# A change to a kernel

A Trainium2 kernel in raw Bass. Each change is traced through the code before it is run; then its result is given, and at the end why.

## The inputs

From the reference program:

~~~python
D_MODEL = 1024
BATCH = 1
SEQ = 256
DEPTH = 1
EPS = 1e-6
GRID_W = 64
D_MIX = D_MODEL
GLA_HEADS = 4
GLA_DK = 64
GLA_DV = 128
GLA_KEY_WIDTH = GLA_HEADS * GLA_DK
GLA_WIDTH = GLA_HEADS * GLA_DV
GLA_GATE_RANK = 16
GLA_GATE_NORM = 16.0
GLA_CHUNK = 64
ATT_HEADS = 8
ATT_KV_HEADS = 2
ATT_HEAD_DIM = 64
ATT_WIDTH = ATT_HEADS * ATT_HEAD_DIM
ATT_KV_WIDTH = ATT_KV_HEADS * ATT_HEAD_DIM
Q_BLOCK = 128
ROPE_THETA = 10000.0
N_GROUPS = 8
EXPERTS_PER_GROUP = 8
N_EXPERTS = N_GROUPS * EXPERTS_PER_GROUP
TOP_K = 2
D_EXPERT = 512
MOE_BLOCK = 128
IN_SIZES = (GLA_KEY_WIDTH, GLA_KEY_WIDTH, GLA_WIDTH, GLA_WIDTH,
            GLA_GATE_RANK, GLA_GATE_RANK,
            ATT_WIDTH, ATT_KV_WIDTH, ATT_KV_WIDTH)
D_IN = 2336
N_MEM = 256
NORM_EPS = 1e-6
NEG_INF = -1e30
MIX_WIDTH = D_MODEL
MOBA_WIDTH = MIX_WIDTH // 2
RET_WIDTH = MIX_WIDTH - MOBA_WIDTH
MOBA_HEAD_DIM = 64
MOBA_HEADS = MOBA_WIDTH // MOBA_HEAD_DIM
MOBA_BLOCK = 256
MOBA_TOPK = 3
MOBA_Q_BLOCK = 32
def setup_inputs(seed=0):
    out = dict(first_inputs(seed))
    for name, value in second_inputs(seed + 1).items():
        if name != "x":
            out[name + "_2"] = value
    return out
def setup_inputs(seed=0):
    import zlib
    import numpy as np
    out = dict(_drawn_inputs(seed))
    spreads = {}
    factors = {'gla_up_fwd_bias': 2.936,
     'gla_out_gain': 3.78,
     'q_norm_gain': 2.859,
     'k_norm_gain': 2.768,
     'b_group': 4.863,
     'b_expert': 5.897,
     'att_out_gain': 4.025,
     'norm2_gain': 2.816}
    for name, (base, spread) in spreads.items():
        noise = np.random.default_rng([zlib.crc32(name.encode()), seed]).standard_normal(out[name].shape)
        drawn = base * np.exp(spread * noise) if base else spread * noise
        out[name] = __import__('jax').numpy.asarray(drawn.astype(out[name].dtype))
    for name, factor in factors.items():
        out[name] = (out[name] * factor).astype(out[name].dtype)
    return out
~~~

## The kernel

This version passes the check below. Parts that the changes do not touch are left out, as marked.

~~~python
from contextlib import ExitStack
import numpy as np
import concourse.bass as bass
from concourse import mybir
F32 = mybir.dt.float32
I32 = mybir.dt.int32
ALU = mybir.AluOpType
ACT = mybir.ActivationFunctionType
AX = mybir.AxisListType
P = 128
SEQ, D = 256, 1024
TT = SEQ // P
KD = D // P
EPS = 1e-6
GLA_H, GLA_DK, GLA_DV, GLA_CHUNK, GLA_RANK = 4, 64, 128, 64, 16
GATE_NORM = 16.0
GQA_H, GQA_KV, HD = 8, 2, 64
NG, EPG, NE, F_EXP = 8, 8, 64, 512
# ... lines 19 to 27 left out
MOBA_H, RET_H, RET_DK, RET_DV = 8, 4, 64, 128
CROSS_H, CROSS_D = 4, 256
D_FF = 2816
KF = D_FF // P
# ... lines 32 to 36 left out
DOWN_UNITS = [4, 4, 4, 4, 4, 2]
RING, SLOT = 6, 4096
TOK = 32
BATCH = 4
NB = NE // BATCH
# ... lines 42 to 46 left out
PRE_UNITS = 8
# ... lines 48 to 51 left out
def shape_constants():
# ... lines 53 to 61 left out
    cols = {
# ... lines 63 to 67 left out
        "slot": np.tile(np.arange(TOK), (P, 1)),
# ... lines 69 to 83 left out
    at, n = {}, 0
    for name, a in cols.items():
        at[name] = (n, n + a.shape[1])
# ... lines 87 to 110 left out
def build(nc, t_in, consts, out):
    c1_at, c2_at = consts["c1_at"], consts["c2_at"]
    with ExitStack() as ctx:
# ... lines 114 to 116 left out
        for signal, stages in (
                ("ss", "n1 mm att n2 fin pm om+pc oc+pf of"),
                ("rstd", "n1 mm gqa att n2 fin pm ret om+pc oc+pf of"),
                ("n", "mix mix2 pc cmix pf"),
                ("tp", "n1 mm mix n2 pm mix2 pc cmix pf"),
                ("Ta", "n1 mm mix n2 pm mix2 pc cmix pf"),
                ("Tv", "n1 mm mix n2 pm mix2 pc cmix pf")):
            base = 0
            for group in stages.split():
# ... lines 126 to 132 stand in the diff
            for stage, n in zip("in out in2 out2 cq co".split(), counts):
                if (stage, signal) != ("out", "ev0"):
                    counted[f"{stage}_{signal}"] = ("all_" + signal, base, 1)
                    base += n
        for signal in ("sc", "nm", "exp", "ptp", "PT", "pv"):
            for stage, base in (("gqa", 0), ("moba", 8), ("cross", 14)):
                counted[f"{stage}_{signal}"] = ("attention_" + signal, base, 1)
        for signal, name in (("gs_mm", "sc"), ("gs_tp", "ptp"), ("gs_act", "exp"), ("gs_dve", "PT")):
            counted[signal] = ("attention_" + name, 22, 1)
        for signal, base in (("gu_mm", 0), ("down_mm", 4), ("down_fin", 8)):
            counted[signal] = ("ffn_mm", base, 1)
# ... lines 144 to 152 left out
        def S(name):
            name = counted.get(name, (name,))[0]
            if name not in sems:
                sems[name] = ctx.enter_context(nc.semaphore(name))
            return sems[name]
        def at(name, value):
            _, base, stride = counted.get(name, (name, 0, 1))
            return S(name), base + stride * value
        ring = sb("ring", RING * SLOT)
        x = sb("x", TT * D).rearrange("p (t d) -> p t d", t=TT)
        xn = sb("xn", TT * D).rearrange("p (t d) -> p t d", t=TT)
# ... lines 164 to 172 left out
        row_gain = sb("row_gain", 2 * D).rearrange("p (r d) -> p r d", r=2)
        col_gain = sb("col_gain", 7 * KD).rearrange("p (r k) -> p r k", r=7)
        moe_gain = sb("moe_gain", KD)[:, :]
        stat = sb("stat", 128)
        rounds_i = sb("rounds_i", 1, I32)
        def C1(name, lo=0, hi=None):
            a, b = c1_at[name]
            return c1[:, a + lo:(b if hi is None else a + hi)]
        def C2(name, lo=0, hi=None):
# ... lines 182 to 184 left out
        bank = [ctx.enter_context(nc.psum_tensor(f"bank{i}", [P, 512], F32)) for i in range(8)]
# ... lines 186 to 188 left out
        def slot(g):
            return ring[:, (g % RING) * SLOT:(g % RING + 1) * SLOT]
# ... lines 191 to 266 left out
        in2_scale = stat[:, 112:114]
        mem_junk = aux[:, 1024:3072].rearrange("p (t d) -> p t d", t=TT)
        memT = c2[:, :].rearrange("p (k s) -> p k s", k=KD)
        post_scratch = slot(POST_SCRATCH)
# ... lines 271 to 278 left out
        r_scores = aux[:, 6144:7680].rearrange("p (h c) -> p h c", h=RET_H)
        r_square = post_scratch[:, 2048:3072].rearrange("p (t c) -> p t c", t=TT)
        rope_tmp = xn_flat.rearrange("p (n t c) -> p n t c", n=4, t=TT)
        ret_o = xn_flat[:, 0:1024].rearrange("p (t c) -> p t c", t=TT)
# ... lines 283 to 285 left out
        ffT = big[:, 0:KF * SEQ].rearrange("p (k s) -> p k s", k=KF)
        down_T = 2 * [aux[:, 3072:6144], aux[:, 0:3072]] + [aux[:, 3072:6144], aux[:, 6144:7680]]
        down_S = [post_scratch[:, 1024 * n:1024 * (n + 1)] for n in range(4)] + [c2[:, 0:1024], c2[:, 1024:1536]]
        down_p1 = c2[:, 1536:2048]
        down_V, down_Q, down_R = row_gain[:, 1, 0:512], row_gain[:, 1, 512:1024], big[:, 5632:6144]
        y_gained = post_scratch[:, 0:D]
# ... lines 292 to 297 stand in the diff
        def chunks(w):
            return w.rearrange("(k p) c -> p k c", p=P)
        slot_read = {0: ("in_mm", 2), 1: ("in_mm", 4), 2: ("in_mm", 6), 3: ("in_mm", 8), 4: ("in_mm", 10),
                     6: ("out_mm", TT + 1), 7: ("out_mm", TT + 2)}
        G2 = PRE_UNITS + len(MOE_UNITS)
        post = []
        def cols_unit(w, c, signal, value):
            post.append((chunks(w)[:, :, c:c + 512], lambda s: s.rearrange("p (k c) -> p k c", k=KD), signal, value))
        for u, c in enumerate(IN2_UNITS):
            cols_unit(t_in["w_in_2"][0], c, "in2_mm", 2 * u + 2)
        for u in range(2):
            cols_unit(t_in["w_out_2"][0], 512 * u, "out2_mm", TT + u + 1)
        for u in range(2):
            cols_unit(t_in["w_cq_2"][0], 512 * u, "cq_mm", 2 * u + 2)
        for u in range(2):
            cols_unit(t_in["w_co_2"][0], 512 * u, "co_mm", TT + u + 1)
        for u in range(N_GU):
            w = t_in["w_gate_up_2"][0]
# ... lines 316 to 319 left out
        for n, kn in enumerate(DOWN_UNITS):
            post.append((chunks(t_in["w_down_2"][0])[:, 4 * n:4 * n + kn, :],
                         lambda s, m=kn: s[:, 0:m * D].rearrange("p (k c) -> p k c", k=m), "down_mm", n + 1))
# ... lines 323 to 345 left out
        def post_slot(u):
            return slot(POST_SLOTS[u % POST_RING])
# ... lines 348 to 351 left out
        def _(sp):
            for t in range(TT):
                sp.dma_start(x[:, t, :], x_rows[:, t, :]).then_inc(S(f"x_in{t}"), 16)
            for g, (c, n) in enumerate(IN_UNITS):
                src = chunks(t_in["w_in"][0])[:, :, c:c + n]
                dst = slot(g)[:, 0:KD * n].rearrange("p (k c) -> p k c", k=KD)
                if g == 0:
                    sp.dma_start(dst[:, 0:4, :], src[:, 0:4, :]).then_inc(S("w1_first"), 16)
                    sp.dma_start(dst[:, 4:8, :], src[:, 4:8, :]).then_inc(S("w1_in0"), 16)
                else:
                    sp.dma_start(dst, src).then_inc(S(f"w1_in{g}"), 16)
            for g in range(RING, PRE_UNITS):
                sp.wait_ge(*at(*slot_read[g - RING]))
                u = OUT_G.index(g)
                sp.dma_start(slot(g).rearrange("p (k c) -> p k c", k=KD), chunks(t_in["w_out"][0])[:, :, 512 * u:512 * (u + 1)]
                             ).then_inc(S(f"w1_in{g % RING}"), 16)
            def moe_load(u, expert):
# ... lines 369 to 374 stand in the diff
                sp.wait_ge(*at({"gate": "moe_g", "up": "moe_gu", "down": "moe_d"}[part], n))
            def experts_of(b, u):
                return bass.ds(b * BATCH + MOE_UNITS[u][1], 1)
            rows = chunks(t_in["w_ckv_2"][0])
            def resident(dst, k, n, c, signal):
                sp.dma_start(dst.rearrange("p (k c) -> p k c", k=n), rows[:, k:k + n, c:c + D]).then_inc(S(signal), 16)
            for u in range(RING):
                if PRE_UNITS + u - RING == SCRATCH:
                    sp.wait_ge(*at("gla_o", TT))
                    sp.wait_ge(*at("gqa_pv", len(GQA_PAIRS) * TT))
                    sp.wait_ge(*at("mix_n", TT))
                else:
                    sp.wait_ge(*at(*slot_read[PRE_UNITS + u - RING]))
                moe_load(u, bass.ds(MOE_UNITS[u][1], 1))
                if u == 1:
                    sp.wait_ge(*at("mm_tp", TT))
                    resident(row_gain[:, 0, :], 6, 1, 0, "ckw_in")
                    sp.wait_ge(*at("rest_mm", 2))
                    sp.wait_ge(*at("gqa_qk", 1))
                    resident(c1[:, dead:dead + D], 7, 1, 0, "ckw_in")
                if PRE_UNITS + u - RING == SCRATCH:
                    resident(aux[:, 0:4 * D], 0, 4, D, "cvw_in")
# ... lines 397 to 399 left out
            sp.wait_ge(*at("route_mm", TT))
            sp.wait_ge(*at("n2_n", TT))
            resident(xT_[:, :], 4, 2, D, "cvw_in")
            resident(mix_[:, :], 6, 2, D, "cvw_in")
            sp.wait_ge(*at("picked", TT))
            resident(aux[:, 6144:7168], 0, 1, 0, "ckw_in")
            with sp.Fori(0, NB - 1) as b:
                for u in range(RING, 2 * RING):
                    moe_slot_free(u, b * BATCH)
                    moe_load(u, experts_of(b, u))
                for u in range(RING):
                    moe_slot_free(u, b * BATCH + BATCH)
# ... lines 412 to 425 stand in the diff
                    sp.wait_ge(S("moe_d" if part == "down" else "moe_gu"), rounds * NE + (q + 2 - BATCH))
                else:
                    sp.wait_ge(*at(post[u - POST_RING][2], post[u - POST_RING][3]))
                dst = view(post_slot(u))
                if isinstance(src, tuple):
                    for w in range(2):
                        sp.dma_start(dst[:, :, w, :], src[w]).then_inc(S(f"w2_in{u % POST_RING}"), 16)
                else:
                    h = src.shape[1] // 2
                    sp.dma_start(dst[:, 0:h, :], src[:, 0:h, :]).then_inc(S(f"w2_in{u % POST_RING}"), 16)
                    sp.dma_start(dst[:, h:, :], src[:, h:, :]).then_inc(S(f"w2_in{u % POST_RING}"), 16)
            for n, (t, lo, hi) in enumerate(((0, 0, D), (1, 0, 512), (1, 512, D))):
                sp.wait_ge(*at("ffn_x", n + 1))
                sp.dma_start(out_rows[:, t, lo:hi], x[:, t, lo:hi]).then_inc(S("stored"), 16)
            sp.wait_ge(*at("stored", 16 * 3))
        @block.gpsimd
        def _(pool):
            def load(dst, src, name):
                pool.dma_start(dst, src).then_inc(S(name), 16)
# ... lines 445 to 455 left out
            pool_chain = [0]
            def rstd_tile(name, t, col, width=D):
                rstd(name, 1, width, col + t, t + 1)
            def rstd(name, n, width, col, ready):
                pool.wait_ge(*at(f"{name}_ss", ready))
                pool.tensor_scalar(stat[:, col:col + n], stat[:, col:col + n], 1.0 / width, EPS, ALU.mult,
                                   ALU.add).then_inc(S("pool_chain"), 1)
                pool_chain[0] += 1
                pool.wait_ge(*at("pool_chain", pool_chain[0]))
                pool.tensor_tensor(stat[:, col:col + n], stat[:, col:col + n], C1("neghalf", 0, n),
                                   ALU.pow).then_inc(S(f"{name}_rstd"), 1)
# ... lines 467 to 487 left out
            rstd_tile("att", 1, 2, 512)
            pool.wait_ge(*at("gla_o", TT))
            with nc.allow_non_contiguous_dma(reason="router weights, 72 columns"):
                load(w_route[:, :, 0:NG], chunks(t_in["w_group"][0]), "route_in")
                load(w_route[:, :, NG:], chunks(t_in["w_expert"][0]), "route_in")
            load(b_route[:, 0:NG], t_in["b_group"].to_broadcast([P, NG]), "route_in")
            load(b_route[:, NG:], t_in["b_expert"].to_broadcast([P, NE]), "route_in")
            for t in range(TT):
                rstd_tile("n2", t, 4)
            pool.wait_ge(*at("gate_sum", 1))
            pool.tensor_tensor(r8[4], r8[1], rs[5].unsqueeze(2).to_broadcast([P, TT, EPG]), ALU.mult).then_inc(S("pool_chain"), 1)
            pool_chain[0] += 1
            pool.wait_ge(*at("pool_chain", pool_chain[0]))
            pool.tensor_tensor(gate_of.rearrange("p t (g e) -> p t g e", g=NG), rg[2].unsqueeze(3).to_broadcast([P, TT, NG, EPG]),
                               r8[4].unsqueeze(2).to_broadcast([P, TT, NG, EPG]), ALU.mult).then_inc(S("gates"), 1)
            for t in range(TT):
                rstd_tile("fin", t, 6)
            pool.wait_ge(*at("moe_x", 1))
            load(c2[:, 0:consts["c2"].shape[1]], consts["c2"], "c2_in")
            load(row_gain[:, 0, :], t_in["g_post_mix_2"][0:1, :].to_broadcast([P, D]), "postmix_in")
            for t in range(TT):
                rstd_tile("pm", t, 38)
                pool.wait_ge(*at("pm_rstd", t + 1))
                pool.tensor_tensor(in2_scale[:, t:t + 1], stat[:, 38 + t:39 + t], stat[:, 6 + t:7 + t], ALU.mult
# ... lines 512 to 518 stand in the diff
            pool.wait_ge(*at("om_x", TT))
            load(row_gain[:, 0, :], t_in["g_post_ffn_2"][0:1, :].to_broadcast([P, D]), "postffn_in")
# ... lines 521 to 528 stand in the diff
                if b0 is None:
                    pe.wait_ge(*at(f"{name}_n", t + 1))
                    b0 = 4 + 2 * t
                for k in range(KD):
                    i = pe.transpose(bank[b0 + k // 4][:, (k % 4) * P:(k % 4 + 1) * P],
                                     src[:, t, k * P:(k + 1) * P], ident)
                i.then_inc(S(f"{name}_tp"), 1)
            def keep_clock(n, free):
                for _ in range(n):
                    pe.matmul(bank[free][:, 0:P], xn[:, 0, 0:P], xn[:, 0, 0:P], start=True, stop=True)
# ... lines 539 to 555 left out
            def linear_T(name, g, rhsT, j0=0, tiles=slice(0, SEQ), middle=None, free=None):
                w = post_slot(g).rearrange("p (k c) -> p k c", k=KD)
                lo, hi = tiles.start, tiles.stop
# ... lines 559 to 817 left out
            for u in range(2):
                pe.wait_ge(*at(f"w1_in{OUT_G[u] % RING}", 32))
# ... lines 820 to 841 left out
            pe.matmul(bank[3][:, 0:NE], C1("ones"), picked[:, 0, :], start=True, stop=False).then_inc(S("place_mm"), 1)
# ... lines 843 to 845 left out
            pe.matmul(bank[3][:, 0:NE], C1("before"), picked[:, 1, :], start=False, stop=True).then_inc(S("place_mm"), 1)
            pe.matmul(bank[7][:, 0:NE], C1("ones"), picked[:, 1, :], start=False, stop=True).then_inc(S("total_mm"), 1)
            keep_clock(2, 4)
            pe.wait_ge(*at("n2_n", TT))
            def gather(it, half):
                pe.wait_ge(*at("moe_sel", it + 1))
# ... lines 852 to 860 left out
            with pe.Fori(0, rounds) as c, pe.Fori(0, NB) as b:
                it = c * NB + b
                def arrive(part, q):
                    u = MOE_UNITS.index((part, q))
                    pe.wait_ge(*at(f"moe_in{u % RING}", it * 32 + 16 * (u // RING + 1)))
                def hidden(part, q, dst, signal):
                    arrive(part, q)
                    w = slot(PRE_UNITS + MOE_UNITS.index((part, q))).rearrange("p (k c) -> p k c", k=KD)
                    for k in range(KD):
                        if (part, q, k) == ("gate", 0, 4):
                            pe.wait_ge(*at("moe_xg_v", it + 1))
                        for j in range(4):
                            i = pe.matmul(dst[TOK * j:TOK * (j + 1), 0:P], xg[:, k, TOK * q:TOK * (q + 1)],
# ... lines 874 to 876 left out
                def memory_rows(q):
                    t, keys = q % 2, q // 2
                    weights, n, c = (ck_weights, CK_COLS, P + t * CK_COLS) if keys else (cv_weights, CV_COLS, t * CV_COLS)
                    if q == 0:
                        pe.wait_ge(*at("cvw_in", 48))
                        pe.wait_ge(*at("moe_v_ev", it + 1))
# ... lines 883 to 886 left out
                                      weights[k][:, bass.ds(b * n, n)], start=(k == 0), stop=(k == KD - 1))
                def down(q):
                    arrive("down", q)
                    w = slot(PRE_UNITS + MOE_UNITS.index(("down", q))).rearrange("p (k c) -> p k c", k=4)
                    pe.wait_ge(*at("moe_hT", it * BATCH + q + 1))
                    if q >= 2:
# ... lines 893 to 898 stand in the diff
                                          start=(k == 0), stop=(k == 3), tile_position=(0, TOK * m))
                    i.then_inc(S("moe_d"), 1)
                pe.wait_ge(*at("moe_xg_a", it + 1))
                for q in range(BATCH):
                    if q < 2:
                        pe.wait_ge(*at("moe_xadd", it * 4 + 1 + q))
                    hidden("gate", q, bank[q % 2], "moe_g")
                    if q == 0:
                        pe.wait_ge(*at("moe_selg", it + 1))
# ... lines 908 to 910 left out
                        pe.wait_ge(*at("moe_selT", it + 1))
                    if q == 2:
                        memory_rows(2)
                    if q == 3:
                        pe.wait_ge(*at("moe_xadd", it * 4 + 4))
                        gather(it + 1, 0)
# ... lines 917 to 924 left out
                for n in range(4):
                    t, half = n // 2, n % 2
                    if n < 2:
                        pe.wait_ge(*at("moe_y_a", it * (2 * BATCH) + 2 * BATCH - 1 + half))
                        pe.wait_ge(*at("moe_y_v", it * (2 * BATCH) + 2 * BATCH - 1 + half))
# ... lines 930 to 945 left out
            for t in range(TT):
                pe.wait_ge(S("moe_xadd"), rounds * (4 * NB) + 2 + 2 * t)
# ... lines 948 to 968 left out
            pe.wait_ge(S("moe_v_ev"), rounds * NB + 1)
# ... lines 970 to 1053 left out
            pe.wait_ge(*at("ret_decayed", RET_H))
            for t in range(TT):
                pe.wait_ge(*at(f"in2_ev{t}", 5))
            for t in range(TT):
# ... lines 1058 to 1062 left out
                i.then_inc(S("ret_o"), 1)
# ... lines 1064 to 1111 left out
            def gate_up_turn(i):
# ... lines 1113 to 1115 left out
                if i >= 1:
                    pe.wait_ge(*at("ff_h", 4 + 2 * i))
# ... lines 1118 to 1120 left out
            def gate_up_products(i):
                (b11, b12, b21, b22), (t1, t2, t4) = gate_up_parts(i)
                s1, s2, s3, s4 = gs_S
                def block_product(m, left, right, first):
                    for k in range(4):
                        j = pe.matmul(gate_up_bank(i, m), left[:, k, :], right[:, k, :, :], start=(first and k == 0), stop=(k == 3),
# ... lines 1127 to 1140 left out
                    pe.wait_ge(*gs_at("mult11", i - 1))
                pe.wait_ge(*at("ff_h", 4))
                block_product(3, s1, t1, True)
                pe.wait_ge(*gs_at("p7", i))
                block_product(2, gs_x[1][1], t4, False)
                pe.wait_ge(*gs_at("p5", i))
# ... lines 1147 to 1160 stand in the diff
                pe.wait_ge(*at("ff_h", 4 * n + 4))
                pe.wait_ge(*at("down_T", n + 1))
                for name in DOWN_ORDER:
                    if (n, name) == (0, "P1"):
# ... lines 1165 to 1178 stand in the diff
            act_chain = [0]
            def link(i):
                i.then_inc(S("act_chain"), 1)
                act_chain[0] += 1
                act.wait_ge(*at("act_chain", act_chain[0]))
            def squares(name, src, col, junk, ready):
# ... lines 1185 to 1187 left out
            def square(name, src, col, junk, t):
                A(junk[:, t, :], src[:, t, :], ACT.Square, accum_out=stat[:, col + t:col + t + 1]
                  ).then_inc(S(f"{name}_ss"), 1)
            def evac_T(name, gain=None, dst=xT, tiles=range(TT), b0=(4, 6)):
                for t in tiles:
                    act.wait_ge(*at(f"{name}_tp", t + 1))
                    src = bank[b0[t]]
                    if gain is None:
                        i = A(dst[:, 0:4, t * P:(t + 1) * P], src[:, :].rearrange("p (k s) -> p k s", k=4), ACT.Copy)
                    else:
                        for k in range(4):
                            i = A(dst[:, k, t * P:(t + 1) * P], src[:, k * P:(k + 1) * P], ACT.Copy,
                                  scale=col_gain[:, gain, k:k + 1])
                    i.then_inc(S(f"{name}_Ta"), 1)
            def softmax(name, units, pr, key_tiles, score_banks, tile0_out=None):
                heads, NSB, NPR = units // TT, len(score_banks), pr.shape[1]
                for n in range(units):
# ... lines 1205 to 1211 left out
                    A(pr[:, n % NPR, 0:w], src, ACT.Exp, bias=negmax[:, n:n + 1],
                      accum_out=esum[:, n:n + 1]).then_inc(S(f"{name}_exp"), 1)
# ... lines 1214 to 1225 left out
            def in_evac(u):
                c, n = IN_UNITS[u]
                act.wait_ge(*at("in_mm", 2 * u + 1))
                A(proj[:, 0, c:c + n], bank[0][:, 0:n], ACT.Copy, scale=stat[:, 0:1]).then_inc(S("in_ev0"), 1)
# ... lines 1230 to 1248 left out
            for i4 in range(4):
# ... lines 1250 to 1252 left out
                A(key_exp[:, i4, :, :], b.rearrange("p (t w c) -> p t w c", t=TT, w=2)[:, :, 0, :], ACT.Exp,
                  scale=-1.0 / GATE_NORM).then_inc(S("sum_exp"), 1)
            for di in range(2):
                act.wait_ge(*at("rest_mm", di + 1))
                A(key_rest[:, di, :, :].rearrange("p t c -> p (t c)"), bank[6 + di][:, :], ACT.Exp,
                  scale=1.0 / GATE_NORM).then_inc(S("rest_exp"), 1)
# ... lines 1259 to 1262 left out
            for r in range(2):
                A(gqa_qT[:, 2 * r:2 * r + 2, :].rearrange("p r s -> p (r s)"), bank[2 + r][:, :], ACT.Copy,
                  scale=HD ** -0.5).then_inc(S("gqa_T"), 1)
# ... lines 1266 to 1274 left out
            def gla_copies(t):
                act.wait_ge(*at("gla_o", t + 1))
                for odd in range(2):
                    src = bank[6 + odd][:, 0:2 * P].rearrange("p (r d) -> p r d", r=2)
                    for dst, f, name in ((o_gla[:, t, :], ACT.Copy, "gla_oc"), (gate_tmp[:, 1, t, :], ACT.Square, "gla_sq")):
                        A(dst.rearrange("p (r o d) -> p r o d", r=2, o=2)[:, :, odd, :], src, f).then_inc(S(name), 1)
# ... lines 1281 to 1301 left out
            for t in range(TT):
# ... lines 1303 to 1306 left out
                A(xn[:, t, :].rearrange("p (k q) -> p q k", k=KD), x[:, t, :].rearrange("p (q k) -> p q k", k=KD), ACT.Copy,
                  scale=stat[:, 4 + t:5 + t]).then_inc(S("n2_n"), 1)
# ... lines 1309 to 1313 left out
            def gathered(it):
                act.wait_ge(*at("moe_xg_mm", it * 2 + 1))
# ... lines 1316 to 1321 left out
            with act.Fori(0, rounds) as c, act.Fori(0, NB) as b:
                it = c * NB + b
                act.wait_ge(*at("moe_selT_tp", it + 1))
                A(sel_gateT, bank[5][:, 0:SEQ], ACT.Copy).then_inc(S("moe_selT"), 1)
                for q in range(BATCH):
# ... lines 1327 to 1334 left out
                    act.wait_ge(*at("moe_g", it * BATCH + q + 1))
                    A(eg[:, q % 2, :], bank[q % 2][:, 0:P], ACT.Silu).then_inc(S("moe_e"), 1)
                    if q == BATCH - 1:
                        act.wait_ge(*at("moe_gu", it * BATCH + BATCH))
                        gathered(it + 1)
                    act.wait_ge(*at("moe_d", it * BATCH + q + 1))
# ... lines 1341 to 1347 left out
            for t in range(TT):
                act.wait_ge(S("moe_xadd"), rounds * (4 * NB) + 2 + 2 * t)
                square("fin", x, 6, mix, t)
                evac_T("pm", 1, tiles=(t,))
            def evac_even(name, n, dst_of, bank_of, scale=1.0):
                for u in range(n):
                    act.wait_ge(*at(f"{name}_mm", 2 * u + 1))
                    A(dst_of(u), bank_of(u), ACT.Copy, scale=scale).then_inc(S(f"{name}_ev0"), 1)
# ... lines 1356 to 1358 left out
            def in2_evac(u):
# ... lines 1360 to 1362 left out
                A(proj2[:, 0, IN2_UNITS[u]:IN2_UNITS[u] + 512], bank[0][:, :], ACT.Copy, scale=in2_scale[:, 0:1]).then_inc(S("in2_ev0"), 1)
# ... lines 1364 to 1378 left out
            for r in range(2):
                act.wait_ge(*at("m_tp", r + 1))
                A(two_chunks(m_qT, r), bank[2 + r][:, :], ACT.Copy, scale=HD ** -0.5).then_inc(S("m_T"), 1)
# ... lines 1382 to 1391 left out
            for t in range(TT):
                act.wait_ge(*at("ret_o", t + 1))
                A(r_square[:, t, :], bank[6 + t][:, :], ACT.Square).then_inc(S("ret_sq"), 1)
                A(ret_o[:, t, :], bank[6 + t][:, :], ACT.Copy).then_inc(S("ret_oc"), 1)
# ... lines 1396 to 1403 left out
            def y_half(name, t):
                for u in range(2):
                    act.wait_ge(*at(f"{name}_mm", 2 * u + t + 1 if name == "down" else 2 * t + u + 1))
# ... lines 1407 to 1409 left out
            def y_square(name, of, col, t):
                act.wait_ge(*at(f"{name}_ev{t}", 2))
                square(of, y, col, xn, t)
            def y_and_next(name, of, col, nx, next_col, gain):
                y_half(name, 0)
                for t in range(TT):
                    y_square(name, of, col, t)
                    act.wait_ge(*at(f"{of}_x", t + 1))
# ... lines 1418 to 1431 left out
            def gate_up_turned(i):
                j = 2 * (GU_FIRST + i)
                act.wait_ge(*at("gs_tp", i + 1))
                A(ffT[:, j:j + 2, :].rearrange("p k s -> p (k s)"), bank[7][:, :], ACT.Copy).then_inc(S("ff_h"), 2)
            act.wait_ge(*at("ff_h", 4))
# ... lines 1437 to 1448 left out
                if i >= 1:
                    gate_up_turned(i - 1)
                act.wait_ge(*at("gs_mm", 7 * i + 5))
                A(p5, gate_up_bank(i, 3), ACT.Copy).then_inc(S("gs_act"), 1)
            gate_up_rest(GU_SEVEN - 1)
# ... lines 1454 to 1461 stand in the diff
            dve_chain = [0]
            V.memset(xn[:, 0, 0:P], 0.0).then_inc(S("clock_in"), 1)
            def link(i):
                i.then_inc(S("dve_chain"), 1)
                dve_chain[0] += 1
                dve.wait_ge(*at("dve_chain", dve_chain[0]))
            def scaled(name, src, col, gain=None, dst=xn, signal=None, tiles=range(TT)):
                for t in tiles:
                    dve.wait_ge(*at(f"{name}_rstd", t + 1))
                    r = stat[:, col + t:col + t + 1]
                    if gain is None:
                        i = V.tensor_scalar(dst[:, t, :], src[:, t, :], r, None, ALU.mult)
                    else:
                        i = V.scalar_tensor_tensor(dst[:, t, :], src[:, t, :], r, gain, ALU.mult, ALU.mult)
                    i.then_inc(S(signal or f"{name}_n"), 1)
            def evac_T(name, gain=None, dst=xT, tiles=range(TT), b0=(4, 6)):
                for t in tiles:
                    dve.wait_ge(*at(f"{name}_tp", t + 1))
                    src = bank[b0[t] + 1]
                    if gain is None:
                        i = V.tensor_copy(dst[:, 4:8, t * P:(t + 1) * P], src[:, :].rearrange("p (k s) -> p k s", k=4))
                    else:
                        i = V.tensor_tensor(dst[:, 4:8, t * P:(t + 1) * P], src[:, :].rearrange("p (k s) -> p k s", k=4),
                                            col_gain[:, gain, 4:8].unsqueeze(2).to_broadcast([P, 4, P]), ALU.mult)
# ... lines 1486 to 1588 left out
            def gqa_max(n):
                t, h = n // 4, GQA_PAIRS[n % 4][0]
                dve.wait_ge(*at("gqa_sc", n + 1))
                V.tensor_reduce(negmax[:, 8 * t + h:8 * t + h + 3:2], bank[2 + n % 2][:, :].rearrange("p (j s) -> p j s", j=2),
                                AX.X, ALU.max, negate=True).then_inc(S("gqa_nm"), 1)
# ... lines 1594 to 1605 left out
            def gla_squares_sum(t):
                dve.wait_ge(*at("gla_sq", 2 * (t + 1)))
                V.tensor_reduce(stat[:, 8 + 4 * t:12 + 4 * t], gate_tmp[:, 1, t, :].rearrange("p (h d) -> p h d", h=GLA_H),
                                AX.X, ALU.add).then_inc(S("gla_ss"), 1)
# ... lines 1610 to 1667 left out
            def add_out(name, t, u):
                xs = x[:, t, 512 * u:512 * (u + 1)]
                dve.wait_ge(*at(f"{name}_mm", 2 * t + u + 1))
                V.tensor_tensor(xs, xs, bank[(2 * u + t) % 4][:, :], ALU.add).then_inc(S(f"{name}_ev{t}"), 1)
            add_out("out", 0, 0)
            add_out("out", 0, 1)
            add_out("out", 1, 0)
            evac_T("n2", 5, tiles=(0,), b0=(4, 4))
            add_out("out", 1, 1)
            evac_T("n2", 5, tiles=(1,), b0=(4, 4))
            V.memset(stat[:, 120:121], 0.0).then_inc(S("moe_xadd"), 4)
            V.memset(stat[:, 122:123], 0.0).then_inc(S("moe_g"), 1)
# ... lines 1680 to 1685 stand in the diff
            def over(v, n):
                return v.unsqueeze(2).to_broadcast([P, TT, n])
            def pick(t):
                dve.wait_ge(*at("route_mm", t + 1))
                dve.wait_ge(*at("n2_rstd", t + 1))
                link(V.scalar_tensor_tensor(logits[:, t, :], bank[t][:, 0:72], stat[:, 4 + t:5 + t], b_route, ALU.mult, ALU.add))
                ranked, group, most = rg[3][:, t, :], rg[2][:, t, :], rs[11][:, t:t + 1]
                own_group = rt[0][:, t, :].rearrange("p (g e) -> p g e", g=NG)
                link(V.tensor_reduce(rs[0][:, t:t + 1], lg[:, t, :], AX.X, ALU.max))
                link(V.scalar_tensor_tensor(ranked, lg[:, t, :], rs[0][:, t:t + 1], C1("rank8"), ALU.is_equal, ALU.mult))
                link(V.tensor_reduce(most, ranked, AX.X, ALU.max))
                link(V.scalar_tensor_tensor(own_group, ranked.unsqueeze(2).to_broadcast([P, NG, EPG]), most,
                                            le[:, t, :].rearrange("p (g e) -> p g e", g=NG), ALU.is_equal, ALU.mult))
                V.tensor_scalar(group, ranked, most, None, ALU.is_equal)
                link(V.tensor_reduce(r8[0][:, t, :], own_group.rearrange("p g e -> p e g"), AX.X, ALU.add))
                above, below = (rt[n][:, t, :].rearrange("p (i j) -> p i j", i=EPG) for n in (1, 2))
                other = r8[0][:, t, :].unsqueeze(1).to_broadcast([P, EPG, EPG])
                own = r8[0][:, t, :].unsqueeze(2).to_broadcast([P, EPG, EPG])
                V.tensor_tensor(above, other, own, ALU.is_gt)
                link(V.tensor_tensor(below, other, own, ALU.is_ge))
                link(V.copy_predicated(rt[1][:, t, :], C1("lower", 0, NE).bitcast(I32), rt[2][:, t, :]))
                link(V.tensor_reduce(r8[3][:, t, :], above, AX.X, ALU.add))
                V.scalar_tensor_tensor(picked[:, t, :].rearrange("p (g e) -> p g e", g=NG),
                                       r8[3][:, t, :].unsqueeze(1).to_broadcast([P, NG, EPG]), 1.5,
                                       group.unsqueeze(2).to_broadcast([P, NG, EPG]), ALU.is_lt, ALU.mult).then_inc(S("picked"), 1)
# ... lines 1711 to 1732 left out
            link(V.tensor_scalar(rounds_f[0:1, 0:7], C1("rounds")[0:1, :], rs[2][0:1, 0:1], 1.0, ALU.is_lt, ALU.add,
                                 accum_out=rounds_f[0:1, 7:8]))
# ... lines 1735 to 1744 left out
            def gathered(it):
                dve.wait_ge(*at("moe_xg_mm", it * 2 + 2))
                V.tensor_tensor(xg[:, 4:8, :], bank[3][:, :].rearrange("p (k s) -> p k s", k=4),
                                moe_gain[:, 4:8].unsqueeze(2).to_broadcast([P, 4, P]), ALU.mult).then_inc(S("moe_xg_v"), 1)
            gathered(0)
            dve.wait_ge(*at("gates", 1))
            with dve.Fori(0, rounds) as c:
                with dve.Fori(0, NB) as b:
                    it = c * NB + b
                    dve.wait_ge(*at("moe_sel", it + 1))
# ... lines 1755 to 1761 left out
                    dve.wait_ge(*at("moe_xg_mm", it * 2 + 2))
                    dve.wait_ge(*at("moe_selg", it + 1))
                    select(bass.ds(b * BATCH + BATCH, BATCH))
                    for q in range(BATCH):
                        dve.wait_ge(*at("moe_e", it * BATCH + q + 1))
                        dve.wait_ge(*at("moe_gu", it * BATCH + q + 1))
# ... lines 1768 to 1771 left out
                        dve.wait_ge(*at("moe_h", it * BATCH + q + 1))
# ... lines 1773 to 1776 left out
                        dve.wait_ge(*at("moe_d", it * BATCH + q + 1))
# ... lines 1778 to 1783 left out
                    for n in range(4):
                        t, half = n // 2, n % 2
                        xs = x[:, t, half * 512:(half + 1) * 512]
                        dve.wait_ge(*at("moe_cmb", it * 4 + n + 1))
                        V.tensor_tensor(xs, xs, bank[n][:, :], ALU.add).then_inc(S("moe_xadd"), 1)
                V.memset(first_round, 0.0)
                V.tensor_scalar(slots_now, slots_now, float(TOK), None, ALU.add).then_inc(S("moe_round"), 1)
                dve.wait_ge(*at("moe_round", c + 1))
            dve.wait_ge(*at("moe_xadd", rounds * (4 * NB) + 4))
            V.memset(stat[:, 121:122], 0.0).then_inc(S("moe_x"), 1)
# ... lines 1794 to 1813 left out
            def rope(c0, nh, hw, name):
                v = proj2[:, :, c0:c0 + nh * HD].rearrange("p t (h d) -> p t h d", d=HD)
                lo, hi = v[:, :, :, 0:hw], v[:, :, :, hw:2 * hw]
# ... lines 1817 to 1823 left out
                V.tensor_tensor(hi, tmp[2], tmp[3], ALU.add).then_inc(S("rope"), 1)
# ... lines 1825 to 1875 left out
            rope(C_RQ, 2 * RET_H, 32, "ret")
            moba_max(5)
            moba_PT(4)
            dve.wait_ge(*at("r_tp", 2))
            V.tensor_copy(two_chunks(r_kT, 0), bank[7][:, :]).then_inc(S("r_T"), 1)
            moba_PT(5)
            ret_decay(0)
            ret_decay(1)
            in2_evac(4)
# ... lines 1885 to 1902 stand in the diff
            def y_half(name, bank_of):
                for u in range(2):
                    dve.wait_ge(*at(f"{name}_mm", 2 * u + 2 if name == "down" else 2 + u + 1))
                    V.tensor_copy(y[:, 1, 512 * u:512 * (u + 1)], bank_of(u)[:, :]).then_inc(S(f"{name}_ev1"), 1)
            def gained(ev, row, t):
                for u in range(TT):
                    dve.wait_ge(*at(f"{ev}_ev{t}", u + 1))
                link(V.tensor_tensor(y_gained, y[:, t, :], row_gain[:, row, :], ALU.mult))
            def add_normed(of, col, signal, t, parts=1):
                dve.wait_ge(*at(f"{of}_rstd", t + 1))
                for n in range(parts):
                    c = slice(n * D // parts, (n + 1) * D // parts)
                    V.scalar_tensor_tensor(x[:, t, c], y_gained[:, c], stat[:, col + t:col + t + 1], x[:, t, c],
                                           ALU.mult, ALU.add).then_inc(S(signal), 1)
            def y_and_next(name, of, col, row, nx, next_col, gain):
                for t in range(TT):
                    if t == 1:
                        y_half(name, lambda u: bank[product_bank(name, u, 1)])
                    gained(name, row, t)
                    add_normed(of, col, f"{of}_x", t)
# ... lines 1923 to 1939 left out
            def down_rows(n):
                _, _, (s1, s2, s3, s4), a = down_parts(n)
                dve.wait_ge(*at("ff_h", 4 * n + DOWN_UNITS[n]))
# ... lines 1943 to 1981 left out
            for j in range(4):
                dve.wait_ge(*at("ff_silu", j + 1))
                V.tensor_tensor(ffT[:, j, :], ff_e[:, j % 4, :], bank[j % 4][:, SEQ:2 * SEQ], ALU.mult).then_inc(S("ff_h"), 1)
# ... lines 1985 to 1989 left out
            for i in range(GU_SEVEN):
# ... lines 1991 to 2016 left out
                V.tensor_tensor(c21, p1, gate_up_bank(i, 2), ALU.add)
                dve.wait_ge(*at("gs_mm", 7 * i + 7))
                V.tensor_tensor(c12, p1, gate_up_bank(i, 3), ALU.add).then_inc(S("gs_dve"), 1)
# ... lines 2020 to 2023 left out
            for n in range(2, len(DOWN_UNITS)):
                down_sums(n)
            def down_join(dst, a, b, ready, signal=None):
                dve.wait_ge(*at("down_fin", ready))
                i = V.tensor_tensor(dst, a, b, ALU.add)
                if signal:
                    i.then_inc(S(signal), 1)
                else:
                    link(i)
            p = {name: b[:, :] for name, b in DOWN_BANK.items()}
            dve.wait_ge(*at("down_p1", 1))
            down_join(y[:, 0, 0:512], down_p1, p["P2"], 2, "down_ev0")
            down_join(down_V, down_p1, p["P6"], 3)
            down_join(down_Q, down_V, p["P5"], 4)
            down_join(y[:, 0, 512:1024], down_Q, p["P3"], 5, "down_ev0")
            dve.wait_ge(*at("postffn_in", 16))
            gained("down", 0, 0)
# ... lines 2041 to 2048 stand in the diff
        "b_expert", "w_gate", "w_up", "w_down", "final_gain", "mem_2", "g_pre_mix_2", "w_in_2", "w_out_2",
        "g_post_mix_2", "g_pre_cross_2", "g_mem_2", "w_cq_2", "w_ckv_2", "w_co_2", "g_post_cross_2", "g_pre_ffn_2",
        "w_gate_up_2", "w_down_2", "g_post_ffn_2"]
def kernel(**inputs):
    import concourse.bacc as _bacc
    from concourse.bass_utils import run_bass_kernel_spmd as _run
    nc = _bacc.Bacc("TRN2", target_bir_lowering=False, num_devices=1)
    arrays, t_in = {}, {}
# ... lines 2057 to 2059 left out
    for name in _INS:
        t_in[name] = dram(f"in_{name}_dram", np.ascontiguousarray(inputs[name]))
# ... lines 2062 to 2064 left out
    out = nc.dram_tensor("out_0_dram", (1, SEQ, D), F32, kind="ExternalOutput").ap()
    build(nc, t_in, consts, out)
    r = _run(nc, [arrays], core_ids=[0])
    return r.results[0]["out_0_dram"]
~~~

## The check

Each version is built for the chip and then run in the instruction-level simulator with its race detector on. The run must end, and the outputs must be finite and agree with the reference within bounds. A version can fail by a data race, a semaphore race, a deadlock, NaN or inf, wrong values, a read of memory that it has not written, or a refusal by the build. The simulator fills memory that was never written with NaN and refuses most reads of bytes that still belong to an earlier tile.

## Change 1, to the kernel above

~~~diff
--- before.py
+++ after.py
@@ -126,7 +126,7 @@
                 names = group.split("+")
                 for i, stage in enumerate(names):
                     counted[f"{stage}_{signal}"] = ("all_" + signal, base + i + 1 - len(names), len(names))
-                base += (1 if group in ("gqa", "ret") else TT) * len(names)
+                base += (1 if group == "gqa" else TT) * len(names)
         for signal, counts in (("mm", (10, 4, 12, 4, 4, 4)), ("ev0", (5, 2, 6, 2, 2, 2)),
                                ("ev1", (5, 2, 6, 2, 2, 2))):
             base = 0
@@ -292,6 +292,8 @@
         ff_e = xn_flat[:, 0:1024].rearrange("p (i c) -> p i c", i=4)
         DOWN_ORDER = ("P1", "P2", "P6", "P5", "P3", "P7", "P4")
         DOWN_BANK = {name: bank[b] for name, b in zip(DOWN_ORDER, (5, 6, 0, 1, 2, 3, 4))}
+        P4_PARTS = [(DOWN_BANK["P4"], slice(0, 256)), (bank[7], slice(256, 512))]
+        LAST_PARTS = [slice(512, 1024), slice(0, 256), slice(256, 512)]
         x_rows = t_in["x"][0].rearrange("(t p) d -> p t d", p=P)
         mem_rows = t_in["mem_2"][0].rearrange("(t p) d -> p t d", p=P)
         out_rows = out[0].rearrange("(t p) d -> p t d", p=P)
@@ -369,6 +371,11 @@
                 part, _ = MOE_UNITS[u]
                 w = t_in["w_" + part][0, expert].rearrange("e (p k) c -> p (e k c)", p=P)
                 sp.dma_start(slot(PRE_UNITS + u), w).then_inc(S(f"moe_in{u % RING}"), 16)
+            def last_load(expert):
+                w = t_in["w_down"][0, expert].rearrange("e (p k) c -> p (e k c)", p=P)
+                dst, h = slot(PRE_UNITS + 2 * RING - 1), SLOT // 2
+                sp.dma_start(dst[:, 0:h], w[:, 0:h]).then_inc(S(f"moe_in{RING - 1}"), 16)
+                sp.dma_start(dst[:, h:], w[:, h:]).then_inc(S("moe_half"), 16)
             def moe_slot_free(u, done):
                 part, q = MOE_UNITS[u - RING]
                 n = done + q + 1 if u >= RING else done - BATCH + q + 1
@@ -412,14 +419,20 @@
                     moe_load(u, experts_of(b + 1, u))
             for u in range(RING, 2 * RING):
                 moe_slot_free(u, (NB - 1) * BATCH)
-                moe_load(u, experts_of(NB - 1, u))
+                if u < 2 * RING - 1:
+                    moe_load(u, experts_of(NB - 1, u))
+                else:
+                    last_load(experts_of(NB - 1, u))
             sp.wait_ge(*at("rounds_ready", 1))
             rounds = sp.value_load(rounds_i[0:1, 0:1], min_val=1, max_val=MAX_ROUNDS)
             with sp.If(rounds > 1):
                 with sp.Fori(1, rounds) as c, sp.Fori(0, NB) as b:
                     for u in range(2 * RING):
                         moe_slot_free(u, c * NE + b * BATCH)
-                        moe_load(u, experts_of(b, u))
+                        if u < 2 * RING - 1:
+                            moe_load(u, experts_of(b, u))
+                        else:
+                            last_load(experts_of(b, u))
             for u, (src, view, signal, value) in enumerate(post):
                 if u < POST_RING:
                     part, q = MOE_UNITS[RING + (POST_SLOTS[u] - G2) % RING]
@@ -512,7 +525,8 @@
                                    ).then_inc(S("in2_scale"), 1)
             pool.wait_ge(*at("x_final", TT))
             load(row_gain[:, 1, :], t_in["g_post_cross_2"][0:1, :].to_broadcast([P, D]), "postcross_in")
-            rstd("ret", 2 * RET_H, RET_DV, 40, 1)
+            for t in range(TT):
+                rstd("ret", RET_H, RET_DV, 40 + RET_H * t, t + 1)
             for t in range(TT):
                 rstd_tile("om", t, 48)
                 rstd_tile("pc", t, 50)
@@ -521,8 +535,16 @@
             for t in range(TT):
                 rstd_tile("oc", t, 52)
                 rstd_tile("pf", t, 54)
-            for t in range(TT):
-                rstd_tile("of", t, 56)
+            rstd_tile("of", 0, 56)
+            pool.wait_ge(*at("last_ss", 2))
+            pool.tensor_tensor(stat[:, 117:118], stat[:, 114:115], stat[:, 115:116], ALU.add).then_inc(S("pool_chain"), 1)
+            pool.wait_ge(*at("pool_chain", pool_chain[0] + 1))
+            pool.tensor_scalar(stat[:, 117:118], stat[:, 117:118], 1.0, EPS, ALU.mult, ALU.add).then_inc(S("pool_chain"), 1)
+            pool.wait_ge(*at("pool_chain", pool_chain[0] + 2))
+            pool.wait_ge(*at("last_ss", 3))
+            pool.tensor_tensor(stat[:, 116:117], stat[:, 116:117], stat[:, 117:118], ALU.add).then_inc(S("pool_chain"), 1)
+            pool.wait_ge(*at("pool_chain", pool_chain[0] + 3))
+            pool.tensor_tensor(stat[:, 57:58], stat[:, 116:117], C1("neghalf", 0, 1), ALU.pow).then_inc(S("of_rstd"), 1)
         @block.tensor
         def _(pe):
             def transposes(name, src, t, b0=None):
@@ -893,6 +915,8 @@
                         pe.wait_ge(*at("moe_y_a", it * (2 * BATCH) + 2 * q - 2))
                         pe.wait_ge(*at("moe_y_v", it * (2 * BATCH) + 2 * q - 2))
                     for k in range(4):
+                        if (q, k) == (BATCH - 1, 2):
+                            pe.wait_ge(*at("moe_half", it * 16 + 16))
                         for m in range(4):
                             i = pe.matmul(bank[6 + q % 2][TOK * m:TOK * (m + 1), 0:SEQ],
                                           hT[:, q % 2, TOK * k:TOK * (k + 1)], w[:, k, SEQ * m:SEQ * (m + 1)],
@@ -1147,14 +1171,15 @@
                 block_product(3, s4, b22, False)
             for i in range(GU_SEVEN):
                 gate_up_products(i)
-            def down_product(n, name):
+            def down_product(n, name, lo=0, hi=2):
                 w, (t1, t2, t4), (s1, s2, s3, s4), a = down_parts(n)
                 left, right = {"P1": (a[0][0], w[:, 0, :, 0, :]), "P2": (a[0][1], w[:, 1, :, 0, :]), "P3": (s4, w[:, 1, :, 1, :]),
                                "P4": (a[1][1], t4), "P5": (s1, t1), "P6": (s2, t2), "P7": (s3, w[:, 0, :, 1, :])}[name]
                 h = DOWN_UNITS[n] // 2
-                for k in range(h):
-                    i = pe.matmul(DOWN_BANK[name][:, :], left[:, k, :], right[:, k, :], start=(n == 0 and k == 0),
-                                  stop=(n == len(DOWN_UNITS) - 1 and k == h - 1))
+                for b, c in (P4_PARTS[lo:hi] if name == "P4" else [(DOWN_BANK[name], slice(0, 512))]):
+                    for k in range(h):
+                        i = pe.matmul(b[:, c], left[:, k, :], right[:, k, c], start=(n == 0 and k == 0),
+                                      stop=(n == len(DOWN_UNITS) - 1 and k == h - 1))
                 return i
             for n in range(4):
                 post_wait(pe, G_DOWN + n)
@@ -1165,14 +1190,19 @@
                         pe.wait_ge(*gs_at("join", GU_SEVEN - 2))
                     if (n, name) == (0, "P5"):
                         gate_up_turn(GU_SEVEN - 1)
+                    if (n, name) == (0, "P4"):
+                        pe.wait_ge(*at("ff_h", KF))
                     i = down_product(n, name)
                 i.then_inc(S("down_mm"), 1)
             for n in (4, 5):
                 post_wait(pe, G_DOWN + n)
                 pe.wait_ge(*at("down_T", n + 1))
-            for name in DOWN_ORDER:
+            for name in DOWN_ORDER[:-1]:
                 down_product(4, name)
                 down_product(5, name).then_inc(S("down_fin"), 1)
+            for part in range(2):
+                down_product(4, "P4", part, part + 1)
+                down_product(5, "P4", part, part + 1).then_inc(S("down_fin"), 1)
         @block.scalar
         def _(act):
             A = nc.scalar.activation
@@ -1454,8 +1484,10 @@
             gate_up_turned(GU_SEVEN - 1)
             act.wait_ge(*at("down_fin", 1))
             A(down_p1, DOWN_BANK["P1"][:, :], ACT.Copy).then_inc(S("down_p1"), 1)
-            for t in range(TT):
-                y_square("down", "of", 56, t)
+            y_square("down", "of", 56, 0)
+            for n, c in enumerate(LAST_PARTS):
+                act.wait_ge(*at("down_ev1", n + 1))
+                A(xn[:, 1, c], y[:, 1, c], ACT.Square, scale=D ** -0.5, accum_out=stat[:, 114 + n:115 + n]).then_inc(S("last_ss"), 1)
         @block.vector
         def _(dve):
             V = nc.vector
@@ -1680,6 +1712,7 @@
             V.memset(stat[:, 125:126], 0.0).then_inc(S("moe_gu"), 1)
             V.memset(stat[:, 123:124], 0.0).then_inc(S("moe_d"), 1)
             V.memset(stat[:, 124:125], 0.0).then_inc(S("moe_v_ev"), 1)
+            V.memset(stat[:, 126:127], 0.0).then_inc(S("moe_half"), 16 * (NB - 1))
             V.memset(first_round, 1.0)
             V.tensor_copy(slots_now, C1("slot"))
             lg, le = logits[:, :, 0:NG], logits[:, :, NG:]
@@ -1885,18 +1918,20 @@
             moba_output(1)
             ret_decay(2)
             ret_decay(3)
-            dve.wait_ge(*at("ret_sq", TT))
-            V.tensor_reduce(stat[:, 40:48], r_square[:, :, :].rearrange("p t (h d) -> p (t h) d", h=RET_H), AX.X,
-                            ALU.add).then_inc(S("ret_ss"), 1)
-            dve.wait_ge(*at("ret_ss", 1))
-            dve.wait_ge(*at("ret_rstd", 1))
-            ro = ret_o[:, :, :].rearrange("p t (h d) -> p (t h) d", h=RET_H)
-            dve.wait_ge(*at("ret_oc", TT))
-            link(V.tensor_tensor(ro, ro, stat[:, 40:48].unsqueeze(2).to_broadcast([P, TT * RET_H, RET_DV]), ALU.mult))
+            for t in range(TT):
+                dve.wait_ge(*at("ret_sq", t + 1))
+                V.tensor_reduce(stat[:, 40 + RET_H * t:40 + RET_H * (t + 1)],
+                                r_square[:, t, :].rearrange("p (h d) -> p h d", h=RET_H), AX.X, ALU.add).then_inc(S("ret_ss"), 1)
             for t in range(TT):
                 if t == 1:
                     evac_T("mix2", tiles=(0,))
                     in2_evac(5)
+                dve.wait_ge(*at("ret_oc", t + 1))
+                dve.wait_ge(*at("ret_ss", t + 1))
+                dve.wait_ge(*at("ret_rstd", t + 1))
+                ro = ret_o[:, t, :].rearrange("p (h d) -> p h d", h=RET_H)
+                link(V.tensor_tensor(ro, ro, stat[:, 40 + RET_H * t:40 + RET_H * (t + 1)].unsqueeze(2)
+                                     .to_broadcast([P, RET_H, RET_DV]), ALU.mult))
                 dve.wait_ge(*at("rg_silu", t + 1))
                 V.tensor_tensor(mix[:, t, 512:1024], ret_o[:, t, :], ret_g[:, t, :], ALU.mult).then_inc(S("mix2_n"), 1)
             evac_T("mix2", tiles=(1,))
@@ -2041,8 +2076,13 @@
             down_join(y[:, 1, 512:1024], down_Q, p["P7"], 6, "down_ev1")
             down_join(down_R, down_V, p["P7"], 6)
             add_normed("of", 56, "ffn_x", 0)
-            down_join(y[:, 1, 0:512], down_R, p["P4"], 7, "down_ev1")
-            gained("down", 0, 1)
+            for n, (b, c) in enumerate(P4_PARTS):
+                down_join(y[:, 1, c], down_R[:, c], b[:, c], 7 + n, "down_ev1")
+            dve.wait_ge(*at("ffn_x", 1))
+            for n, c in enumerate(LAST_PARTS):
+                dve.wait_ge(*at("down_ev1", n + 1))
+                i = V.tensor_tensor(y_gained[:, c], y[:, 1, c], row_gain[:, 0, c], ALU.mult)
+            link(i)
             add_normed("of", 56, "ffn_x", 1, 2)
 _INS = ["x", "norm1_gain", "w_in", "gla_up_fwd", "gla_up_fwd_bias", "gla_up_bwd", "gla_up_bwd_bias", "gla_out_gain",
         "q_norm_gain", "k_norm_gain", "att_out_gain", "w_out", "norm2_gain", "w_group", "b_group", "w_expert",
~~~

### Trace

1. Hunks in order.
- `counted`: group `ret` now advances the base of `all_rstd` by TT = 2, not 1.
- `P4_PARTS` (bank 4 columns 0:256, bank 7 columns 256:512) and `LAST_PARTS` (512:1024, 0:256, 256:512).
- SP: `last_load` splits the last unit of a batch into halves on `moe_in5` and the new `moe_half`; used for batch NB-1 of round 0 and every batch of later rounds.
- Pool: `ret` rstd per tile (stat 40:44, 44:48); `of` tile 1 computed by hand in stat 114:118 into stat 57.
- PE: wait on `moe_half` in `down(3)` at k = 2; P4 in two banks; wait `ff_h` >= KF before the first P4; `down_fin` now reaches 8.
- ACT: three partial squares, `last_ss`.
- DVE: memset of stat 126 adding 240 to `moe_half`; ret norm per tile; tail join and gain in three parts.

2. `all_rstd` counting. Are Pool increments and bases aligned? Pool does `rstd("ret", RET_H, RET_DV, 40 + RET_H * t, t + 1)` twice, each ending `.then_inc(S(f"{name}_rstd"), 1)`, so ret contributes 2, as the new base says. `om+pc` then starts at base b with stride 2: om t=0 is b+1, pc t=0 b+2, om t=1 b+3, pc t=1 b+4, which is Pool's interleaving. `of` comes last: tile 0 by `rstd_tile`, tile 1 by the final pow with `S("of_rstd")`, so 2. `of_ss` falls to one increment, but `of` is the last group of `ss`, so no base shifts. Counts agree.

3. The ret norm. DVE waits `ret_sq` 1 and reduces r_square[:, 0] to stat 40:44, then waits 2 and reduces to 44:48. ACT raises `ret_sq` and `ret_oc` once per t. Pool waits `ret_ss` t+1, scales, waits its chain, and applies pow with 4 columns of neghalf. DVE at t waits `ret_oc`, `ret_ss` and `ret_rstd` t+1 and multiplies ret_o[:, t, :] in place; shapes are [P,4,128] against [P,4] broadcast. The `link` precedes the product into mix.
Is there a cycle? DVE's second reduce needs PE's second `ret_o`, whose printed waits are `ret_decayed` 4 and `in2_ev` 5, all raised earlier by DVE and ACT. `evac_T` and `in2_evac(5)` keep their position before tile 1's silu wait. No cycle shows.

4. Does scaling tile 0 sooner race with anything on xn_flat[:, 0:512]? `keep_clock` reads xn[:, 0, 0:P], so it is the likely victim. Any such read between the two `ret_o` increments would already be unordered against ACT's copy into ret_o[:, 0, :], which waits only for `ret_o` 1. DVE's multiply follows that copy through `ret_oc`. So the earlier multiply opens no new window there.

5. `moe_half`. NB = 64/4 = 16, so the memset adds 16*15 = 240. PE waits `it * 16 + 16`: it=0 needs 16, it=7 needs 128, it=14 needs 240, all covered by the memset. it=15 needs 256, given by the round-0 tail `last_load`. it=16 (round 1, b=0) needs 272, supplied by that batch's `last_load`. Counts close in every round.
Could the DMA's 16 stand in for the memset's count? `last_load` for unit 11 follows `moe_slot_free(u, (NB - 1) * BATCH)`, whose wait concerns batch 15's use of unit 5. PE reaches that only after it=14's wait on 240, which without the DMA needs the memset. For later rounds the next DMA likewise waits on PE progress beyond the previous `moe_half` wait, so two are never in flight together.
The Trainium skill's DMA page says that a DMA's semaphore should be 0 at first DMA use; here it holds 240. That stays a risk with the hardware advice, but the arithmetic needs the full 256, so partial DMA increments satisfy nothing early.

6. Halves. SLOT//2 = 2048; `down` views w as k=4 blocks of 1024, so k=0,1 lie in the first half and k=2,3 in the second. `arrive` waits `moe_in5` at it*32 + 32, still 16 per load. PE waits `moe_half` before k=2. In batches 0 to 14 the whole unit arrives on `moe_in5`. That unit 11 is ("down", 3) stands in a left-out line (`MOE_UNITS`); the fixed `w_down` in `last_load` and q = BATCH-1 in PE both require it. The slot's reuse waits for `moe_d`, which PE raises after both halves are read.

7. Bank 7 for P4. Who uses it last? `gate_up_turned` copies bank[7] and raises `ff_h` by 2. Since KF = 22 and DVE contributes 4, nine turns give 22. The new wait `pe.wait_ge(*at("ff_h", KF))` stands before P4 of n=0, so ACT's last copy has finished.
Deadlock? `gate_up_turn(GU_SEVEN - 1)` is issued at P5, ahead of P4 in `DOWN_ORDER`, so the ninth copy can occur. ACT's printed path to it is `gate_up_rest` and `gs_tp` 9, with the gate products already issued. This closes.

8. Accumulation in P4. Part 0 has start only at n=0,k=0 in bank 4; part 1 likewise in bank 7. Each `first_mm` clears its own bank, and the other groups are in banks 5, 6, 0, 1, 2, 3. For n=0..3 both parts run by the defaults; the tail runs n=4 and 5 for part 0, then part 1. `down_fin` is 1..6 for P1,P2,P6,P5,P3,P7, then 7 and 8. DVE waits `7 + n`. While it reads bank 4, PE writes bank 7, so no bank conflict arises.

9. Tail on DVE and ACT. `down_ev1`: 1 for 512:1024, 2 for 0:256, 3 for 256:512, matching `LAST_PARTS`. down_R is 512 wide and was linked. ACT squares each part after `down_ev1` n+1 into xn[:, 1, c], disjoint from y, with scale 1/32, so each accumulation is a share of the mean. DVE waits `ffn_x` 1 before overwriting y_gained, which closes the WAR on tile 0's `add_normed`. Three products write y_gained; only the last is linked. VectorE is strict FIFO and the skill describes a drain after each op, so the last one's completion covers the earlier ones.

10. Pool tail. `last_ss` 2 precedes 114+115 into 117; chain +1, then EPS; chain +2 and `last_ss` 3, then 116 += 117; chain +3, then pow into 57. This is mean + EPS raised to -0.5. The chain offsets follow the count left by `rstd_tile("of", 0, 56)`, with no later Pool user printed. DVE waits `of_rstd` 2. Columns 114:118 are first written by ACT or Pool before being read. SP's stores wait `ffn_x` 1, 2, 3 as before.

11. New semaphores are `moe_half` and `last_ss`. Their total against the 256 on the core, of which some are reserved, cannot be formed from the printed lines; nothing printed exceeds it.

12. Weighing. No fault was established. The riskiest new access is P4's write of bank 7, closed by `pe.wait_ge(*at("ff_h", KF))`. The next is the preset `moe_half`, whose counts close at 240 and 256. Remaining doubt lies with the semaphore total, the 240 increment on a semaphore that a DMA also raises, and `MOE_UNITS`. The forecast is that the version passes.

Verdict before the run: it passes the check (chance of passing: 80 in 100).

### Result

The version passed the check. It also gave the right result on a Trainium2 chip.

## Why change 1 passed

A near version failed with a data race:

~~~text
RaceCondition: Single-core race (core 0)
WRITE(ring) without proper synchronization with prior op READ(ring) which is DVE instruction #854, but this WRITE is only synchronized with DVE instructions through #853.
Prior Instruction I-4482 : DVE TensorScalarPtr wait:S[all_rstd]>=24 out=[dt.float32@x_set:[[2048, 128], [1, 1024]]] in=[dt.float32@ring_set+4096:[[24576, 128], [1, 1024]], dt.float32@stat_set+56:[[128, 128], [1, 1]], dt.float32@x_set:[[2048, 128], [1, 1024]]] op0=AluOpType.mult reverse0=False op1=AluOpType.add reverse1=False apply_transpose=False is_tensor_scalar_addr=False is_scalar_tensor_tensor=True is_tensor_tensor_scan=False negate_second_output=False  update:S[ffn_x]++1
[cut]
~~~

From that version to this one:

~~~diff
--- before.py
+++ after.py
@@ -2079,4 +2079,5 @@
             for n, (b, c) in enumerate(P4_PARTS):
                 down_join(y[:, 1, c], down_R[:, c], b[:, c], 7 + n, "down_ev1")
+            dve.wait_ge(*at("ffn_x", 1))
             for n, c in enumerate(LAST_PARTS):
                 dve.wait_ge(*at("down_ev1", n + 1))
~~~

The place most easily broken is the reuse of `y_gained` for the second tile. `add_normed("of", 56, "ffn_x", 0)` reads all 1024 columns. The new gain loop then overwrites them, first in columns 512:1024. Its wait, `down_ev1` >= 1, is met by a join issued before that read. The old code called `gained("down", 0, 1)`, whose wait for `down_ev1` 2 was met by a join issued after the read, so the read was covered there.

`dve.wait_ge(*at("ffn_x", 1))` restores the order. The near version lacks only that line. Its message names the read: DVE #854, columns 1024 wide from the ring, `stat` offset 56, updating `ffn_x`. Its wait is `all_rstd` >= 24: 23 increments stand before `of`, plus 1. The write is synchronized only through #853, likely the linked join into `down_R`. The overwriting instruction is cut from the message; likely it is the first gain product, since the second waits for `down_ev1` 2, raised after #854.

The deciding rule, as the message shows it: a VectorE write after a VectorE read of the same bytes needs a wait or an explicit drain that covers the read. The Trainium skill's VectorE page warns that the DRAIN is no fence for read-after-write. The near version on a chip: not run.

The trace in hindsight. The forecast was right. Step 9 decided it: it names the `ffn_x` 1 wait as what orders the overwrite of `y_gained` after tile 0's `add_normed`. Step 12 ranked bank 7 and `moe_half` above that place.

Step 9 also leans on the drain for the three products, though the VectorE page says the DRAIN is not a visibility fence; the linked semaphore carries that order.

Steps 3, 4 and 7 rest partly on left-out PE, ACT or DVE lines, step 6 on `MOE_UNITS`, and step 9 on where `y` lies.

The result settles the doubts about the semaphore total, `MOE_UNITS` and the preset of 240 for the simulator and the chip run.

To carry over. When a whole-row operation that reuses a scratch buffer is split into parts, check that the first part's own wait covers the previous reader of that buffer, even on the same VectorE queue; a count raised before that read does not.
